# A change to a kernel

A Trainium2 kernel in raw Bass. Each change is traced through the code before it is run; then its result is given, and at the end why.

## The inputs

From the reference program:

~~~python
D_MODEL = 1024
BATCH = 1
SEQ = 512
DEPTH = 2
GRID_W = 64
CTX_LEN = 256
EPS = 1e-6
A_HEADS = 4
A_QK_DIM = 64
A_V_DIM = 2 * A_QK_DIM
B_HEADS = 8
B_HEAD_DIM = 64
A_Q_W = A_HEADS * 2 * A_QK_DIM
A_V_W = A_HEADS * A_V_DIM
B_W = B_HEADS * B_HEAD_DIM
ATTN_SPLITS = [A_Q_W, 2 * A_Q_W, 2 * A_Q_W + A_V_W, 2 * A_Q_W + A_V_W + B_W, 2 * A_Q_W + A_V_W + 2 * B_W]
ATTN_IN_W = 2 * A_Q_W + A_V_W + 3 * B_W
ATTN_OUT_W = A_V_W + B_W
Q_BLOCK = 128
NA_ROWS = 8
NA_COLS = 16
ROPE_BASE = 10000.0
CHUNK = 128
C_GROUPS = 8
C_WIDTH = D_MODEL
C_GROUP_W = C_WIDTH // C_GROUPS
PEER_HEADS = 8
N_KEYS = 128
N_EXPERTS = N_KEYS * N_KEYS
PEER_KEY_DIM = 256
PEER_HALF = PEER_KEY_DIM // 2
PEER_TOPK = 16
PEER_BLOCK = 128
N_ATTN_LAYERS = (DEPTH + 1) // 2
N_CHUNK_LAYERS = DEPTH // 2
kernel_name = "hybrid_diffattn_natten_chunkgmlp_peer_prefix"
_drawn_inputs = setup_inputs
def setup_inputs(seed: int = 0) -> dict:
    key = jax.random.key(seed)
    ks = jax.random.split(key, 26)
    D = D_MODEL
    La, Lc = N_ATTN_LAYERS, N_CHUNK_LAYERS
    def nrm(k, shape, s):
        return jax.random.normal(k, shape, jnp.float32) * s
    return {
        "x": nrm(ks[0], (BATCH, SEQ, D), 1.0),
        "c": nrm(ks[1], (BATCH, D), 1.0),
        "ctx": nrm(ks[2], (BATCH, CTX_LEN, D), 1.0),
        "c_ctx": nrm(ks[3], (D,), 1.0),
        "w_mod": nrm(ks[4], (DEPTH, D, 6 * D), D ** -0.5),
        "b_mod": nrm(ks[5], (DEPTH, 6 * D), 0.02),
        "attn_w_in": nrm(ks[6], (La, D, ATTN_IN_W), D ** -0.5),
        "attn_w_out": nrm(ks[7], (La, ATTN_OUT_W, D), ATTN_OUT_W ** -0.5),
        "lambda_q1": nrm(ks[8], (La, A_QK_DIM), 0.1),
        "lambda_k1": nrm(ks[9], (La, A_QK_DIM), 0.1),
        "lambda_q2": nrm(ks[10], (La, A_QK_DIM), 0.1),
        "lambda_k2": nrm(ks[11], (La, A_QK_DIM), 0.1),
        "subln_g": 1.0 + nrm(ks[12], (La, A_V_DIM), 0.05),
        "na_rpb": nrm(ks[13], (La, B_HEADS, 2 * NA_ROWS - 1, 2 * NA_COLS - 1), 0.5),
        "chunk_w_in": nrm(ks[14], (Lc, D, 2 * C_WIDTH), D ** -0.5),
        "chunk_b_in": nrm(ks[15], (Lc, 2 * C_WIDTH), 0.02),
        "chunk_ln_g": 1.0 + nrm(ks[16], (Lc, C_WIDTH), 0.05),
        "chunk_ln_b": nrm(ks[17], (Lc, C_WIDTH), 0.02),
        "chunk_w_s": nrm(ks[18], (Lc, C_GROUPS, CHUNK, CHUNK), CHUNK ** -0.5),
        "chunk_b_s": 1.0 + nrm(ks[19], (Lc, C_GROUPS, CHUNK), 0.05),
        "chunk_w_out": nrm(ks[20], (Lc, C_WIDTH, D), C_WIDTH ** -0.5),
        "peer_w_query": nrm(ks[21], (DEPTH, D, PEER_HEADS * PEER_KEY_DIM), D ** -0.5),
        "peer_sub_keys": nrm(ks[22], (DEPTH, PEER_HEADS, 2, N_KEYS, PEER_HALF), PEER_HALF ** -0.5),
        "peer_u": nrm(ks[23], (DEPTH, N_EXPERTS, D), D ** -0.5),
        "peer_v": nrm(ks[24], (DEPTH, N_EXPERTS, D), PEER_HEADS ** -0.5),
        "final_norm_g": 1.0 + nrm(ks[25], (D,), 0.05),
    }
def setup_inputs(seed=0):
    import zlib
    import numpy as np
    out = dict(_drawn_inputs(seed))
    spreads = {}
    factors = {'lambda_k1': 5.891, 'lambda_q2': 6.397, 'chunk_b_in': 3.39, 'chunk_ln_b': 4.607}
    for name, (base, spread) in spreads.items():
        noise = np.random.default_rng([zlib.crc32(name.encode()), seed]).standard_normal(out[name].shape)
        drawn = base * np.exp(spread * noise) if base else spread * noise
        out[name] = jnp.asarray(drawn.astype(out[name].dtype))
    for name, factor in factors.items():
        out[name] = (out[name] * factor).astype(out[name].dtype)
    return out
~~~

## The kernel

This version passes the check below. Parts that the changes do not touch are left out, as marked.

~~~python
import math
from contextlib import ExitStack
import numpy as np
import concourse.bass as bass
from concourse import mybir
F32 = mybir.dt.float32
F32R = mybir.dt.float32r
BF16 = mybir.dt.bfloat16
F16 = mybir.dt.float16
U32 = mybir.dt.uint32
ACT = mybir.ActivationFunctionType
ALU = mybir.AluOpType
AX = mybir.AxisListType.X
P = 128
D = 1024
KT = D // P
T = 512
TT = T // P
# ... lines 19 to 25 left out
HA, HB, DH = 4, 8, 64
QK_SCALE = DH ** -0.5
LAM_INIT = 0.8 - 0.6 * math.exp(-0.3 * 0)
EPS = 1e-6
PH, NKEY, TOPK = 8, 128, 16
HP = 2 * PH
# ... lines 32 to 66 left out
    def __init__(self, eng, sem, start=0):
        self.eng, self.sem, self.n = eng, sem, start
# ... lines 69 to 72 left out
def backbone(nc, a, out):
    with ExitStack() as ctx:
        def sb(name, kib, shape, dt=F32):
            return nc.alloc_sbuf_tensor_at(name, shape, dt, offset=BASE + int(kib * 1024))
        def sem(name):
            return ctx.enter_context(nc.semaphore(name))
        hT = sb("hT", 0, [P, KT, T])
        mods = sb("mods", 16, [P, DEPTH, 6 * KT, 2])
        ones = sb("ones", 16.75, [P, P])
        ident = sb("ident", 17.25, [P, P])
# ... lines 83 to 88 left out
        roots = sb("roots", 20, [P, 2, TT])
# ... lines 90 to 125 left out
        inhi = [sb(f"inhi{n}", at, [P, CW], F32R) for n, at in enumerate((124, 126, 202, 204))]
# ... lines 127 to 130 left out
        btab = [sb(f"btab{n}", at, [P, 2, 16, GRID_W]) for n, at in enumerate((40, 174))]
# ... lines 132 to 135 left out
        ATbuf = [sb(f"ATbuf{n}", at, [P, 2 * TK]) for n, at in enumerate((120, 48))]
        Abuf = [sb(f"Abuf{n}", at, [P, 2 * TK]) for n, at in enumerate((126, 194))]
# ... lines 138 to 143 left out
        lng = sb("lng", 40, [P, D])
        lnb = sb("lnb", 44, [P, D])
        bsb = sb("bsb", 48, [P, KT, P])
        wsT = sb("wsT", 52, [P, KT, P])
        bvrow = sb("bvrow", 56, [1, D])
        bvlo = sb("bvlo", 56, [1, D], F32R)
        bvhi = sb("bvhi", 65, [1, D], F32R)
# ... lines 151 to 155 left out
        vsb = sb("vsb", 72, [P, TT, D])
        yT = sb("yT", 88, [P, KT, T])
        uT = sb("uT", 104, [P, KT, T])
        xhi = sb("xhi", 40, [P, KT, T], F32R)
        xlo = sb("xlo", 56, [P, KT, T], F32R)
        Uraw = [sb(f"Uraw{n}", 72 + 8 * n, [P, KT, 2 * P]) for n in range(3)]
        Ulo = [sb(f"Ulo{n}", 72 + 8 * n, [P, KT, 2 * P], F32R) for n in range(3)]
        Uhi = [sb(f"Uhi{n}", 96 + 4 * n, [P, KT, P], F32R) for n in range(3)]
# ... lines 164 to 170 stand in the diff
        aidx = sb("aidx", 188, [P, NPK], U32)
        picked = sb("picked", 188.5, [P, PH, TOPK])
        row_no = sb("row_no", 22.625, [P, 1])
        act_st = [sb("act_st0", 196, [P, T]), sb("act_st1", 20, [P, T])]
# ... lines 175 to 178 left out
        ghi = sb("ghi", 88, [P, KT, T], F32R)
        glo = sb("glo", 24, [P, KT, T], F32R)
        yhi = sb("yhi", 24, [P, KT, T], F32R)
        ylo = sb("ylo", 88, [P, KT, T], F32R)
        mixhi = [[sb(f"mixhi{part}_{n}", at, [P, CW], F32R) for n, at in enumerate(places)]
                 for part, places in enumerate(((72, 74, 104, 106), (120, 122, 124, 126)))]
# ... lines 185 to 191 left out
        Ahot = [sb(f"Ahot{n}", at, [P, 2, TOK, P], F16) for n, at in enumerate((148, 156, 180))]
        Bhot = [sb(f"Bhot{n}", at, [P, TOK, P], F16) for n, at in enumerate((154, 162, 184))]
# ... lines 194 to 209 left out
        Vraw = [sb(f"Vraw{n}", at, [P, D]) for n, at in enumerate((108, 112, 84, 196, 200))]
        Vhi = [sb(f"Vhi{n}", at, [P, D], F32R) for n, at in enumerate((116, 120, 88))]
        Vlo = [sb(f"Vlo{n}", at, [P, D], F32R) for n, at in enumerate((124, 128, 92))]
        act = [sb(f"act{n}", at, [P, TD]) for n, at in enumerate((132, 80, 82, 72))]
        Gin = [sb(f"Gin{n}", at, [P, NCHT, NGRP, CHT]) for n, at in enumerate((166, 96))]
# ... lines 215 to 220 left out
        ps = ctx.enter_context(nc.psum_tensor("ps", [P, 8, T], F32))
        def scores_of(u):
            b = 3 * (u % 2)
            return ps[:, b:b + 3, :].rearrange("p b n -> p (b n)").rearrange("p (m k) -> p m k", m=2)
# ... lines 225 to 231 left out
        W_IN = 0
# ... lines 233 to 239 left out
        slot_of, landed_by, before = [], [], []
        taken = [[] for _ in range(RING + 1)]
        for n, (kind, layer, c) in enumerate(chunks):
# ... lines 243 to 250 left out
        IN_BANKS = 6
# ... lines 252 to 261 left out
        def columns(c, f, x, xl):
            lo = ring_lo[slot_of[W_IN + c]]
# ... lines 264 to 268 left out
        def tokens(c, x, xl, tt):
            lo = ring_lo[slot_of[W_IN + c]]
            cols = slice(tt * P, (tt + 1) * P)
            def operands(k):
                w = inhi[(c * KT + k) % 4][:, :]
                return (x[:, k, cols], w), (xl[:, k, cols], w), (x[:, k, cols], lo[:, k, :])
            return operands
        for c, (name, dst) in enumerate((("rope", qaT), ("rope", kaT), ("v", va), ("copy", qbT), ("copy", kbT),
                                         ("v", vb))):
            if name == "v":
                for tt in range(KK):
                    x, xl, at = (xinhi, xinlo, tt) if tt < TT else (xchi, xclo, tt - TT)
                    use = in_bank()
                    bank = ps[:, use % IN_BANKS, :]
                    in_job(c, use, bank, tokens(c, x, xl, at))
                    in_evicted("copy", use, dst[:, tt, :], bank)
                continue
            for f in range(4):
                use = in_bank()
                bank = ps[:, use % IN_BANKS, :]
                in_job(c, use, bank, columns(c, f, xinhi, xinlo))
                in_evicted(name, use, dst[:, f, 0:T], bank)
            if c in (1, 4):
                for pair in range(2):
                    use = in_bank()
                    bank = ps[:, use % IN_BANKS, :]
                    for f in range(2):
                        in_job(c, use, bank[:, f * TC:(f + 1) * TC], columns(c, 2 * pair + f, xchi, xclo), f)
                    in_evicted("copy", use, dst[:, 2 * pair:2 * pair + 2, T:TK],
# ... lines 298 to 300 left out
        def in_read(i):
            c, k = i // KT, i % KT
            return (in_used, c * (KT - 1) + k + 1) if k < KT - 1 else (proj_mm, sum(job[0] <= c for job in in_jobs))
# ... lines 304 to 307 left out
        modall_in = [sem(f"modall_in{c}") for c in range(2 * D // CW)]
# ... lines 309 to 313 left out
        def first_bank(i):
            return ps[:, 7 if i >= 2 else 5, :]
# ... lines 316 to 323 left out
        sq_ready = sem("sq_ready")
        sq_used = sem("sq_used")
        sq_paired = sem("sq_paired")
        sq_summed = sem("sq_summed")
# ... lines 328 to 334 stand in the diff
        spread_mm = sem("spread_mm")
        orms_ready = sem("orms_ready")
        var_ready = sem("var_ready")
        std_ready = sem("std_ready")
        rinv_ready = sem("rinv_ready")
        x_scaled = sem("x_scaled")
        x_ready = sem("x_ready")
# ... lines 342 to 387 left out
        mix_used = sem("mix_used")
# ... lines 389 to 392 left out
        x_split = sem("x_split")
# ... lines 394 to 413 left out
        v_mm = sem("v_mm")
# ... lines 415 to 444 left out
        def pieces(u):
            return ((0, 4), (4, KK)) if maps(u) == 1 else ((0, 4), (4, 8), (8, 2 * KK))
        def turned_before(u):
            return sum(len(pieces(w)) for w in range(max(u, 0)))
# ... lines 449 to 456 stand in the diff
        NORM_BANK = [6, 6, 0, 2, 0, 2]
        SPLIT_AS = {0: (xinhi, xinlo), 1: (xchi, xclo), 2: (xhi, xlo), 3: (ghi, glo), 4: (xhi, xlo)}
        MIX = [(W_OUT, h_mm, 4), (W_OUT + 1, h_mm, KT), (W_GIN, v_mm, TT), (W_GIN + 1, v_mm, 2 * TT),
               (W_GIN + 2, u_mm, 4), (W_GIN + 3, u_mm, KT), (W_GOUT, h_mm, KT + 4), (W_GOUT + 1, h_mm, 2 * KT)]
# ... lines 461 to 466 left out
        def mix_read(i):
            g, k = i // KT, i % KT
            return (mix_used, g * (KT - 1) + k + 1) if k < KT - 1 else MIX[g][1:]
# ... lines 470 to 472 left out
        NQ1 = 3
        def qhi_of(layer, n):
            return qhi_first[layer][n] if n < NQ1 else qhi_ring[n % 6]
        def query_bank(n):
            return ps[:, (2, 3, 1, 0)[n] if n < 4 else 2 + n % 2, :]
        R_BANK = 6
        def pair_of(m):
            return m // 2 % 3, slice(m % 2 * P, m % 2 * P + P)
        def up_bank(m):
            return ps[:, m % 2, :]
        def hot_bank(half):
            return ps[:, 2 + half % 4, :]
        def down_bank(d):
            return ps[:, (d + 2) % KT, :]
# ... lines 487 to 493 left out
        def chunk_used(n):
            kind, layer, c = chunks[n]
            if kind == "attn_in":
                return proj_mm, sum(job[0] <= c for job in in_jobs)
# ... lines 498 to 501 left out
            if kind == "query":
                return q_mm, layer * HP + 4 * (c + 1)
            return (v_mm, TT * (c + 1)) if c < 2 else (u_mm, 4 * (c - 1))
        block = ctx.enter_context(nc.Block())
        @block.sync
        def _(sp):
            sp.dma_start(cond[:, :, :], a["cond"]).then_inc(consts_in, 16)
            sp.dma_start(bmod[:, :, :], a["b_mod"]).then_inc(consts_in, 16)
            sp.dma_start(ones[:, :], a["ones"]).then_inc(consts_in, 16)
            sp.dma_start(ident[:, :], a["ident"]).then_inc(consts_in, 16)
# ... lines 512 to 558 left out
            sp.wait_ge(mix_used, 1)
# ... lines 560 to 593 left out
            def peer_loads(layer):
                def load_U(pair):
                    if pair >= 3:
                        sp.wait_ge(up_mm, layer * NT + 2 * (pair - 2))
                    sp.dma_start(Uraw[pair % 3][:, :, :], a["UT"][layer, pair]).then_inc(U_in[pair % 3], 16)
# ... lines 599 to 654 left out
        def _(act_e):
# ... lines 656 to 663 left out
            def stats(n, while_added=None, while_summed=None):
# ... lines 665 to 667 left out
                for k in range(KT):
                    if k == 2 and while_added is not None:
                        while_added()
                    if n >= 2:
                        added, count = ((h_added, n_mixer[0]), (dn_added, n_peer[0]),
                                        (h_added, n_mixer[1]), (dn_added, n_peer[1]))[n - 2]
                        act_e.wait_ge(added, count - KT + k + 1)
                    nc.scalar.activation(squares(n, k), src[:, k, :], ACT.Square).then_inc(sq_ready, 1)
                if while_summed is not None:
                    while_summed()
                act_e.wait_ge(ms_ready, n + 1)
                if n >= 2:
                    nc.scalar.activation(roots[:, 0, :], roots[:, 0, :], ACT.Sqrt).then_inc(rms_ready, 1)
                else:
                    nc.scalar.activation(RINV[n][:, 0:width], RINV[n][:, 0:width], ACT.Sqrt).then_inc(rms_ready, 1)
            def shift(n):
                src, width, dst, layer, sh, sc, who = NORMS[n]
                for k in range(KT):
                    act_e.wait_ge(x_scaled, n * KT + k + 1)
                    to = SPLIT_AS[n][0] if n in SPLIT_AS else dst
                    nc.scalar.activation(to[:, k, :], dst[:, k, :], ACT.Identity,
                                         bias=mods[:, layer, sh + k, who:who + 1]).then_inc(x_ready, 1)
# ... lines 690 to 697 left out
            def row_to_sbuf(n):
                act_e.wait_ge(row_mm, n + 1)
                nc.scalar.copy(modrow[:, n, :], ps[0:2, n, :]).then_inc(row_out, 1)
# ... lines 701 to 785 left out
            def split_query(layer, n):
# ... lines 787 to 790 left out
                if 3 <= n < 6:
                    act_e.wait_ge(x_split, (2 * layer + 1) * KT)
                elif n >= 6:
                    act_e.wait_ge(q_mm, layer * HP + max(NQ1, n - 5))
# ... lines 795 to 798 left out
            def peer_route(layer):
# ... lines 800 to 804 left out
                def split_U(m):
                    slot, cols = pair_of(m)
                    act_e.wait_ge(U_in[slot], 16 * sum(w % 3 == slot for w in range(m // 2 + 1))
# ... lines 808 to 872 left out
            def v_out(c):
                for tt in range(TT):
                    act_e.wait_ge(v_mm, c * TT + tt + 1)
                    nc.scalar.activation(vsb[:, tt, c * CW:(c + 1) * CW], ps[:, c * TT + tt, :],
                                         ACT.Gelu_apprx_tanh).then_inc(v_gelu, 1)
            def u_out(c):
                for f in range(4 * c, 4 * c + 4):
                    act_e.wait_ge(u_mm, f + 1)
                    nc.scalar.activation(uT[:, f, :], ps[:, f, :], ACT.Gelu_apprx_tanh,
                                         bias=bu[:, f:f + 1]).then_inc(u_gelu, 1)
# ... lines 883 to 905 left out
            norm(4, lambda: queries(1, 0, NQ1))
# ... lines 907 to 910 left out
        def _(pe):
            def chunk_landed(n):
                pe.wait_ge(w_in[slot_of[n]], landed_by[n])
            def modulation(i):
# ... lines 915 to 917 left out
                for j in range(4):
                    col = (4 * i + j) * 2
                    mm = nc.tensor.matmul(ps[:, 7, col:col + 1], macc[:, i % 2, j * P:(j + 1) * P],
                                          ones[:, 0:1], start=True, stop=True)
                mm.then_inc(mod_mm, 1)
            def modulation_rows(n):
                i = FIRST_ORDER[n]
                pe.wait_ge(modall_in[i], 16)
                for k in range(KT):
                    if k == 2 and n > 0:
                        modulation_columns(n - 1)
                    mm = nc.tensor.matmul(ps[0:2, n, :], condS[:, k, :], modall[:, i, k, :],
                                          start=(k == 0), stop=(k == KT - 1))
                mm.then_inc(row_mm, 1)
            def modulation_columns(n):
                i = FIRST_ORDER[n]
                pe.wait_ge(row_out, n + 1)
                for j in range(4):
                    mm = nc.tensor.transpose(first_bank(i)[:, (4 * i + j) * 2:(4 * i + j) * 2 + 2],
                                             modrow[:, n, j * P:(j + 1) * P], ident[0:2, 0:2])
                mm.then_inc(mod_mm, 1)
            def norm(n):
                pe.wait_ge(sq_added, n + 1)
                nc.tensor.matmul(ps[:, NORM_BANK[n], 0:NORMS[n][1]], ones[:, :], squares(n, 0), start=True, stop=True
# ... lines 942 to 962 stand in the diff
            norm(0)
            modulation_rows(1)
            pe.wait_ge(ms_ready, 1)
            norm(1)
# ... lines 967 to 969 left out
            def rotate(rope):
                pe.wait_ge(rope_raw, rope + 1)
                at_least(pe, rope_out, rope)
                nc.tensor.matmul(ps[:, IN_BANKS, :], rot[:, :], ropes[rope], start=True, stop=True
                                 ).then_inc(rope_mm, 1)
            for i in range(NIN * KT):
# ... lines 976 to 981 left out
                for job_c, use, bank, operands, shared in in_jobs:
                    if job_c != c:
                        continue
                    if k == 0 and shared != 1 and use >= IN_BANKS:
                        kind, count = bank_user[use - IN_BANKS]
                        pe.wait_ge(rope_raw if kind == "rope" else proj_out, count)
                    if k == 0 and shared == 0:
                        nc.tensor.matmul(ps[:, use % IN_BANKS, :], zero_row[:, :],
                                         zero_row[:, 0:1].to_broadcast([1, T]), start=True, stop=False)
                    for n, (w, x) in enumerate(operands(k)):
                        mm = nc.tensor.matmul(bank, w, x, start=(shared is None and k == 0 and n == 0),
# ... lines 993 to 1004 left out
            pe.wait_ge(proj_out, sum(e[0] == "copy" for e in in_evict))
            pe.wait_ge(rope_out, 2 * HA)
            def scores(u):
# ... lines 1008 to 1010 left out
                for m, c0, c1 in ((0, 0, T), (1, 0, TC), (1, TC, TK), (0, T, TK)):
                    lo = DH * m
                    if (m, c1) == (0, TK):
                        pe.wait_ge(bank_shared, u + 1)
                    mm = nc.tensor.matmul(scores_of(u)[:, m, c0:c1], q[lo:lo + DH, h, qt * P:(qt + 1) * P],
                                          kx[lo:lo + DH, h, c0:c1], start=True, stop=True)
# ... lines 1017 to 1019 left out
            def turn(u, n):
# ... lines 1021 to 1023 left out
                for b in range(b0, b1):
                    mm = nc.tensor.transpose(turned[:, (b - b0) * P:(b - b0 + 1) * P],
                                             Abuf[u % 2][:, b * P:(b + 1) * P], ident[:, :])
# ... lines 1027 to 1045 left out
            def square_sum(u):
                pe.wait_ge(osq_ready, u + 1)
                nc.tensor.matmul(osums[:, u:u + 1], osq[:, u % 2, :], ones[:, 0:1], start=True, stop=True
                                 ).then_inc(osum_mm, 1)
            def spread_roots(u):
                pe.wait_ge(o_out, u - 1)
                pe.wait_ge(spread_ready, NORM_AT[u] + 1)
                nc.tensor.matmul(ps[:, 7, :], ones[:, :], rspread[:, :], start=True, stop=True).then_inc(spread_mm, 1)
            scores(0)
            scores(1)
            for u in range(NU + 1):
# ... lines 1057 to 1064 left out
                if u in NORM_AT:
                    spread_roots(u)
                if u < NU:
                    turn(u, 0)
# ... lines 1069 to 1077 stand in the diff
                        for i, (w, x) in enumerate(tile(g, k, j)):
                            mm = nc.tensor.matmul(bank, w, x, start=(k == 0 and i == 0),
                                                  stop=(k == KT - 1 and i == 2 and bias is None))
                        if k == KT - 1:
                            if bias is not None:
                                mm = bias(g, bank)
                            mm.then_inc(sem, 1)
                    if k < KT - 1:
                        mm.then_inc(mix_used, 1)
                    if after is not None:
                        after(k)
            def weights_still(hi, lo):
                def tile(g, k, j):
                    cols = slice(j * P, j * P + P)
                    r = mix_row(g * KT + k)
                    whi, wlo = mixhi_of(g * KT + k)[:, cols], ring_lo[mix_slot(g * KT)][:, r, cols]
                    return (whi, hi[:, r, :]), (whi, lo[:, r, :]), (wlo, hi[:, r, :])
                return tile
            def tokens_still(hi, lo):
                def tile(g, k, j):
                    rows = slice(j * P, j * P + P)
                    whi, wlo = mixhi_of(g * KT + k)[:, :], ring_lo[mix_slot(g * KT)][:, k, :]
                    return (hi[:, k, rows], whi), (lo[:, k, rows], whi), (hi[:, k, rows], wlo)
                return tile
            def v_bias(g, bank):
# ... lines 1103 to 1106 left out
            def peer_route(layer):
                def key_scores(n):
                    i = layer * HP + n
                    pe.wait_ge(q_out, i + 1)
                    at_least(pe, S_ready, i - 1)
                    for r in range(TT):
# ... lines 1113 to 1130 stand in the diff
                for n in range(NQ1, HP):
                    i = layer * HP + n
                    pe.wait_ge(U_split, layer * (HP + REST_AT) + n + 1)
                    if n >= 4:
                        pe.wait_ge(q_out, i - 1)
                    for k in range(KT):
                        mm = query(n, k)
# ... lines 1138 to 1141 left out
                def turn_picks(r):
# ... lines 1143 to 1145 left out
                    for n in range(4):
                        mm = nc.tensor.transpose(ps[:, 6 + r % 2, n * P:(n + 1) * P],
                                                 pick[r][:, n, :, :].rearrange("p h k -> p (h k)"), ident[:, :])
                    mm.then_inc(pickT_mm, 1)
                def up(m):
# ... lines 1151 to 1157 left out
                    for k in range(KT):
                        hi, lo = Uhi[(HP + m) % 3][:, k, :], Ulo[slot][:, k, cols]
                        for j, (w, x) in enumerate(((hi, xhi), (hi, xlo), (lo, xhi))):
# ... lines 1161 to 1181 left out
            def peer_dense(layer):
                pe.wait_ge(G_out, (layer + 1) * TD // 4)
                pe.wait_ge(pickT_out, (layer + 1) * RD)
                for m in range(NT):
# ... lines 1186 to 1188 left out
                    for d in range(KT):
# ... lines 1190 to 1192 left out
                        for j, (w, x) in enumerate(((Vhi, Hhi), (Vhi, Hlo), (Vlo, Hhi))):
                            mm = nc.tensor.matmul(down_bank(d)[:, P:T], w[m % 3][:, cols], x[m % 3][:, :],
                                                  start=(m == 0 and j == 0), stop=(m == NT - 1 and j == 2))
                        if m == NT - 1:
                            if d == 0:
                                pe.wait_ge(acc_done, (layer + 1) * NPK)
                            mm = nc.tensor.transpose(down_bank(d)[:, 0:P], acc[:, cols], ident[:, :])
# ... lines 1200 to 1202 left out
                for j in range(len(SUMMED)):
# ... lines 1204 to 1207 left out
            def late_sums(n):
                for j in range(2, len(SUMMED)):
                    square_sums(n, j)
                spread_norm(n)
            mix_products(0, o_split, 0, weights_still(ohi, olo), h_mm)
            mix_products(1, o_split, 0, weights_still(ohi, olo), h_mm, None, early_sums(2))
            late_sums(2)
            peer_route(0)
# ... lines 1216 to 1222 stand in the diff
            pe.wait_ge(v_normed, TT)
            pe.wait_ge(u_gelu, KT - 2)
            for g in range(KT):
                at_least(pe, y_ready, g - 1)
                for tt in range(TT):
                    mm = nc.tensor.matmul(ps[:, 4 + g % 2, tt * P:(tt + 1) * P], vsb[:, tt, g * P:(g + 1) * P],
                                          wsT[:, g, :], start=True, stop=True)
                mm.then_inc(sv_mm, 1)
            for g in range(6, 8):
                if g == 7:
                    pe.wait_ge(y_ready, KT)
                mix_products(g, y_split, 0, weights_still(yhi, ylo), h_mm, None, early_sums(4) if g == 7 else None)
# ... lines 1235 to 1238 left out
        def _(pool):
# ... lines 1240 to 1244 left out
                                            mixhi_of(i)[:, :].bitcast(F32), ALU.subtract).then_inc(mix_split, 1)
            def pair(n, k):
                pool.wait_ge(sq_ready, n * KT + k + 2)
# ... lines 1248 to 1258 stand in the diff
                                            qhi_of(layer, n)[:, :, :].bitcast(F32), ALU.subtract
                                            ).then_inc(U_split, 1)
                for m in range(REST_AT):
# ... lines 1262 to 1266 left out
            def peer_rows(layer):
# ... lines 1268 to 1281 left out
                    pool.wait_ge(act_stored[n], 16 * (layer + 1) * NT // 2)
                for p in range(TOPK):
                    gather_act(p)
                for p in range(NPK):
# ... lines 1286 to 1292 stand in the diff
            peer_rows(0)
            mix_rest(2 * KT, 6 * KT + 4)
            for k in range(KT):
                pool.wait_ge(y_hi, k + 1)
# ... lines 1297 to 1302 left out
        def _(dve):
            step = Chain(dve, dve_step)
            def modulation(layer, n0, n1, who):
# ... lines 1306 to 1308 left out
                bank = first_bank(n0 // 4) if first else ps[:, 7, :]
                sums = bank[:, col + 2 * n0:col + 2 * n1].rearrange("p (n w) -> p n w", w=2)[:, :, 0:who]
                step(nc.vector.scalar_tensor_tensor(
                    out=mods[:, layer, n0:n1, 0:who], in0=sums, scalar=1.0 if first else float(D),
                    in1=bmod[:, layer, n0:n1].unsqueeze(2).to_broadcast([P, n1 - n0, who]),
                    op0=ALU.mult, op1=ALU.add))
                for sc in (sc1, sc2):
                    if n0 <= sc < n1:
                        step(nc.vector.tensor_scalar(mods[:, layer, sc:sc + KT, 0:who],
                                                     mods[:, layer, sc:sc + KT, 0:who], 1.0, None, ALU.add))
# ... lines 1319 to 1335 stand in the diff
                    ins = nc.vector.tensor_tensor(squares(n, 0), squares(n, 0), squares(n, k), ALU.add)
                    if k < KT - 1:
                        step(ins)
                ins.then_inc(sq_added, 1)
                dve.wait_ge(sq_used, n + 1)
                nc.vector.tensor_scalar(inv[:, 0:width], ps[:, NORM_BANK[n], 0:width], EPS, None, ALU.add
                                        ).then_inc(ms_ready, 1)
                dve.wait_ge(rms_ready, n + 1)
                nc.vector.reciprocal(inv[:, 0:width], inv[:, 0:width]).then_inc(rinv_ready, 1)
            def rest_of_x(n, k, done=xin_split):
                _, _, dst, layer, sh, _, who = NORMS[n]
                hi, lo = SPLIT_AS[n]
                dve.wait_ge(x_ready, n * KT + k + 1)
                nc.vector.scalar_tensor_tensor(out=lo[:, k, :], in0=dst[:, k, :],
                                               scalar=mods[:, layer, sh + k, who:who + 1],
                                               in1=hi[:, k, :].bitcast(F32), op0=ALU.add, op1=ALU.subtract
                                               ).then_inc(done, 1)
            def scaled(n):
                src, width, dst, layer, sh, sc, who = NORMS[n]
                if n >= 2:
                    dve.wait_ge(rspread_mm, n - 1)
                    inv = ps[:, R_BANK, :]
# ... lines 1358 to 1361 left out
                for k in range(KT):
                    scale = fing[:, k:k + 1] if sc is None else mods[:, layer, sc + k, who:who + 1]
                    nc.vector.scalar_tensor_tensor(out=dst[:, k, :], in0=src[:, k, :], scalar=scale,
                                                   in1=inv, op0=ALU.mult, op1=ALU.mult).then_inc(x_scaled, 1)
                    if split and k >= 1:
                        rest_of_x(n, k - 1, x_split)
                if split:
                    rest_of_x(n, KT - 1, x_split)
            def sum_part(m):
# ... lines 1371 to 1377 left out
                for k in range(rows):
                    w, c = modw[mslot[m]][:, k, :], condS[:, part * rows + k, 0:1]
                    if part == 0 and k == 0:
                        ins = nc.vector.tensor_scalar(macc[:, i % 2, :], w, c, None, ALU.mult)
                    else:
                        ins = nc.vector.scalar_tensor_tensor(out=macc[:, i % 2, :], in0=w, scalar=c,
                                                             in1=macc[:, i % 2, :], op0=ALU.mult, op1=ALU.add)
# ... lines 1385 to 1412 left out
            for i in range(NIN * KT):
# ... lines 1414 to 1421 left out
                if i - 1 in ROPE_AT:
# ... lines 1423 to 1426 left out
                    nc.vector.tensor_tensor(ropes[rope], ropes[rope], ropetmp[:, :], ALU.add).then_inc(rope_out, 1)
# ... lines 1428 to 1441 left out
            def maxima(u):
# ... lines 1443 to 1460 left out
                nc.vector.tensor_scalar(nmx[:, j:j + 2], mx[:, j:j + 2], -QK_SCALE, None,
                                        ALU.mult).then_inc(nmax_ready, 1)
            def probabilities(u):
# ... lines 1464 to 1474 left out
                if kind == "diff":
                    to = Abuf[u % 2][:, 0:TK]
                    last = nc.vector.scalar_tensor_tensor(out=to, in0=Ebuf[:, (j + 1) % 4, :], scalar=nlr[:, u:u + 1],
                                                          in1=Ebuf[:, j % 4, :], op0=ALU.mult, op1=ALU.add)
                else:
                    for m in range(2):
                        last = nc.vector.tensor_scalar(Abuf[u % 2][:, m * TK:(m + 1) * TK], Ebuf[:, (j + m) % 4, :],
                                                       rz[:, j + m:j + m + 1], None, ALU.mult)
                last.then_inc(probs_ready, 1)
            def mean_squares():
                dve.wait_ge(osum_mm, HEAD_END)
                z0 = zs[:, 0:2 * HEAD_END:2]
                step(nc.vector.scalar_tensor_tensor(out=oms[:, 1, :], in0=z0, scalar=EPS, in1=z0,
                                                    op0=ALU.mult, op1=ALU.mult))
                nc.vector.scalar_tensor_tensor(out=oms[:, 0, :], in0=osums, scalar=float(D // P), in1=oms[:, 1, :],
                                               op0=ALU.mult, op1=ALU.add).then_inc(oms_ready, 1)
            def spread(h):
                roots = oms[:, 0, h * TT:(h + 1) * TT].unsqueeze(2).to_broadcast([P, TT, P])
                nc.vector.tensor_tensor(rspread[:, :].rearrange("p (r t) -> p r t", r=TT), roots,
                                        ident[:, :].unsqueeze(1).to_broadcast([P, TT, P]), ALU.mult
                                        ).then_inc(spread_ready, 1)
            def normed(h):
                dve.wait_ge(spread_mm, h + 1)
                nc.vector.scalar_tensor_tensor(out=oT[:, h, :], in0=oT[:, h, :], scalar=subg8[:, :],
                                               in1=ps[:, 7, :], op0=ALU.mult, op1=ALU.mult).then_inc(o_normed, 1)
# ... lines 1500 to 1507 left out
            for u in range(NU):
# ... lines 1509 to 1511 left out
                if u == INV_AT:
                    dve.wait_ge(orms_ready, 1)
                    step(nc.vector.reciprocal(oms[:, 0, :], oms[:, 1, :]))
# ... lines 1515 to 1528 left out
            def add_projection(layer):
                for f in range(KT):
                    dve.wait_ge(h_mm, layer * KT + f + 1)
# ... lines 1532 to 1537 stand in the diff
            def peer_route(layer):
                def picks(r):
                    chosen = pick[r]
                    carry_wait()
# ... lines 1542 to 1563 left out
                    for a0, a1, nb in ((0, FULL, TOPK), (FULL, TOPK, SHORT)):
                        shape = [P, PH, a1 - a0, nb]
                        c0 = 0 if a0 == 0 else FULL * TOPK
                        last = nc.vector.tensor_tensor(
                            cand[:, 0, :, c0:c0 + (a1 - a0) * nb].rearrange("p h (a b) -> p h a b", b=nb),
                            topv[:, :, 0, a0:a1].unsqueeze(3).to_broadcast(shape),
                            topv[:, :, 1, 0:nb].unsqueeze(2).to_broadcast(shape), ALU.add)
# ... lines 1571 to 1577 left out
                    step(nc.vector.scalar_tensor_tensor(
                        out=rank[:, 0, :, :], in0=shifted[:, 1, :, :], scalar=float(FULL - FULL * TOPK // SHORT),
                        in1=shifted[:, 0, :, :], op0=ALU.add, op1=ALU.max))
                    step(nc.vector.tensor_scalar(rank[:, 1, :, :], rank[:, 0, :, :], float(SHORT),
                                                 float(FULL * (TOPK - SHORT)), ALU.mult, ALU.add))
                    step(nc.vector.scalar_tensor_tensor(
                        out=rank[:, 1, :, :], in0=rank[:, 0, :, :], scalar=float(TOPK), in1=rank[:, 1, :, :],
                        op0=ALU.mult, op1=ALU.min))
                    step(nc.vector.tensor_tensor(rank[:, 1, :, :], candi[:, :, :], rank[:, 1, :, :], ALU.subtract))
                    shape = [P, PH, TOPK, TOPK]
                    for half, keys in enumerate((key1[:, :, :], chosen[:, 2, :, :])):
                        step(nc.vector.tensor_tensor(eq[:, :, :, :],
                                                     iota16[:, :].unsqueeze(1).unsqueeze(1).to_broadcast(shape),
# ... lines 1591 to 1598 left out
                    if r == 0:
# ... lines 1600 to 1603 left out
                        nc.vector.tensor_scalar(aidx[:, :].rearrange("p (h k) -> p h k", h=PH), key1[:, :, :],
                                                float(T), row_no[:, 0:1], ALU.mult, ALU.add).then_inc(idx_ready, 1)
# ... lines 1606 to 1694 left out
            def peer_dense(layer):
# ... lines 1696 to 1699 left out
                def gated(m):
# ... lines 1701 to 1704 left out
                    nc.vector.tensor_tensor(Hf[m % 2][:, :].rearrange("p (c t) -> p c t", t=CHT),
                                            act[m % 4][:, :].rearrange("p (c t) -> p c t", t=CHT),
                                            Gin[q % 2][:, :, m % NGRP, :], ALU.mult).then_inc(H_step, 1)
                def rounded(m):
# ... lines 1709 to 1745 left out
                for d in range(KT):
                    dve.wait_ge(dn_last, layer * KT + d + 1)
                    nc.vector.scalar_tensor_tensor(out=hT[:, d, :], in0=down_bank(d),
                                                   scalar=mods[:, layer, g2 + d, 0:1], in1=hT[:, d, :],
                                                   op0=ALU.mult, op1=ALU.add).then_inc(dn_added, 1)
# ... lines 1751 to 1767 left out
            nc.vector.tensor_scalar(rstd[:, 0, :], bnag[:, :, 1], EPS, None, ALU.add).then_inc(var_ready, 1)
            dve.wait_ge(std_ready, 1)
            step(nc.vector.reciprocal(rstd[:, 1, :], rstd[:, 0, :]))
            for tt in range(TT):
# ... lines 1772 to 1774 left out
                nc.vector.tensor_tensor(row, row, lnb[:, :], ALU.add).then_inc(v_normed, 1)
            dve.wait_ge(u_gelu, KT)
            for g in range(KT):
# ... lines 1778 to 1782 left out
                nc.vector.tensor_tensor(yT[:, g, :], svb[:, g % 2, :], uT[:, g, :], ALU.mult).then_inc(y_ready, 1)
# ... lines 1784 to 1853 left out
~~~

## The check

Each version is built for the chip and then run in the instruction-level simulator with its race detector on. The run must end, and the outputs must be finite and agree with the reference within bounds. A version can fail by a data race, a semaphore race, a deadlock, NaN or inf, wrong values, a read of memory that it has not written, or a refusal by the build. The simulator fills memory that was never written with NaN and refuses most reads of bytes that still belong to an earlier tile.

## Change 1, to the kernel above

~~~diff
--- before.py
+++ after.py
@@ -164,7 +164,6 @@
         qhi_first = [[sb(f"qhi{layer}_{n}", at, [P, KT, P], F32R) for n, at in enumerate(places)]
                      for layer, places in enumerate(((112, 116, 96), (112, 116, 104)))]
         qhi_ring = [sb(f"qhi{n}", at, [P, KT, P], F32R) for n, at in enumerate((96, 100, 104, 28, 32, 36))]
-        rdiag = sb("rdiag", 108, [P, TT, P])
         vrow = [sb(f"vrow{n}", at, [P, D]) for n, at in enumerate((60, 64, 68, 182))]
         acc = sb("acc", 74, [P, D])
         eidx = sb("eidx", 187.5, [P, NPK], U32)
@@ -328,7 +327,8 @@
         sq_added = sem("sq_added")
         ms_ready = sem("ms_ready")
         rms_ready = sem("rms_ready")
-        rdiag_ready = sem("rdiag_ready")
+        root_ready = sem("root_ready")
+        sq_joined = sem("sq_joined")
         rspread_mm = sem("rspread_mm")
         oms_ready = sem("oms_ready")
         spread_ready = sem("spread_ready")
@@ -449,8 +449,12 @@
         sh1, sc1, g1, sh2, sc2, g2 = [KT * n for n in range(6)]
         NORMS = [(hT, T, xm, 0, sh1, sc1, 0), (ctxT, TC, xc, 0, sh1, sc1, 1), (hT, T, xm, 0, sh2, sc2, 0),
                  (hT, T, xm, 1, sh1, sc1, 0), (hT, T, xm, 1, sh2, sc2, 0), (hT, T, xm, None, None, None, 0)]
-        PAIRS = (0, 2, 4)
-        SUMMED = (0, 2, 4, 6, 7)
+        SUMMED = (0, 2, 4, 6)
+        POOL_PAIRS = {2: 0, 3: 2, 4: 0, 5: 2}
+        def paired(n, j):
+            if j < POOL_PAIRS[n]:
+                return sq_paired, sum(POOL_PAIRS[w] for w in range(2, n)) + j + 1
+            return sq_joined, sum(len(SUMMED) - POOL_PAIRS[w] for w in range(2, n)) + j - POOL_PAIRS[n] + 1
         def squares(n, k):
             return sq8[n % 2][k][:, :] if n >= 2 else NORMS[n][2][:, k, :]
         RINV = [rinv, rinvc, rinv, rinv, rinv, rinv]
@@ -942,21 +946,20 @@
                                  ).then_inc(sq_used, 1)
             def square_sums(n, j):
                 k = SUMMED[j]
-                if k in PAIRS:
-                    pe.wait_ge(sq_paired, (n - 2) * len(PAIRS) + j + 1)
-                else:
-                    pe.wait_ge(sq_ready, n * KT + k + 1)
+                pe.wait_ge(*paired(n, j))
                 sums = ps[:, NORM_BANK[n], 0:TT]
                 if j == 0:
                     nc.tensor.matmul(sums, zero_row[:, :], zero_row[:, 0:TT], start=True, stop=False)
                 for r in range(TT):
                     mm = nc.tensor.matmul(sums[:, r:r + 1], squares(n, k)[:, r * P:(r + 1) * P], ones[:, 0:1],
-                                          start=False, stop=(k == KT - 1 and r == TT - 1))
+                                          start=False, stop=(j == len(SUMMED) - 1 and r == TT - 1))
                 mm.then_inc(sq_summed, 1)
             def spread_norm(n):
-                pe.wait_ge(rdiag_ready, n - 1)
-                nc.tensor.matmul(ps[:, R_BANK, :], ones[:, :], rdiag[:, :, :].rearrange("p r t -> p (r t)"),
-                                 start=True, stop=True).then_inc(rspread_mm, 1)
+                pe.wait_ge(root_ready, n - 1)
+                for r in range(TT):
+                    mm = nc.tensor.matmul(ps[:, R_BANK, r * P:(r + 1) * P], roots[:, 1, r:r + 1].to_broadcast([P, P]),
+                                          ident[:, :], start=True, stop=True)
+                mm.then_inc(rspread_mm, 1)
             pe.wait_ge(consts_in, 64)
             pe.wait_ge(cond_ready, 1)
             modulation_rows(0)
@@ -1069,9 +1072,21 @@
                 if u >= 1:
                     av(u - 1)
             pe.wait_ge(o_out, NU)
-            def mix_products(g, ready, count, tile, sem, bias=None, after=None):
+            def mix_products(g, ready, count, tile, sem, bias=None, after=None, rounded=None):
                 for k in range(KT):
                     pe.wait_ge(mix_split, g * KT + k + 1)
+                    if rounded is not None and k < KT - 1:
+                        pe.wait_ge(x_ready, rounded + k + 1)
+                        for j in range(4):
+                            for i in (0, 2):
+                                w, x = tile(g, k, j)[i]
+                                nc.tensor.matmul(ps[:, g % 2 * 4 + j, :], w, x, start=(k == 0 and i == 0), stop=False)
+                        pe.wait_ge(ready, count + k + 1)
+                        for j in range(4):
+                            w, x = tile(g, k, j)[1]
+                            mm = nc.tensor.matmul(ps[:, g % 2 * 4 + j, :], w, x, start=False, stop=False)
+                        mm.then_inc(mix_used, 1)
+                        continue
                     pe.wait_ge(ready, count + k + 1)
                     for j in range(4):
                         bank = ps[:, g % 2 * 4 + j, :]
@@ -1113,18 +1128,23 @@
                         mm = nc.tensor.matmul(ps[:, 4 + n % 2, r * P:(r + 1) * P], qT[n % 2][:, r * P:(r + 1) * P],
                                               keysT[:, n, :], start=True, stop=True)
                     mm.then_inc(score_done, 1)
-                def query(n, k):
+                def query(n, k, terms=(0, 2, 1)):
                     slot, cols = query_tile(layer, n)
                     hi, lo = qhi_of(layer, n)[:, k, :], ring_lo[slot][:, k, cols]
-                    for j, (w, x) in enumerate(((hi, xhi), (hi, xlo), (lo, xhi))):
+                    pairs = ((hi, xhi), (hi, xlo), (lo, xhi))
+                    for j in terms:
+                        w, x = pairs[j]
                         mm = nc.tensor.matmul(query_bank(n), w, x[:, k, :],
-                                              start=(k == 0 and j == 0), stop=(k == KT - 1 and j == 2))
+                                              start=(k == 0 and j == 0), stop=(k == KT - 1 and j == 1))
                     return mm
                 pe.wait_ge(U_split, layer * (HP + REST_AT) + NQ1)
                 for k in range(KT):
+                    pe.wait_ge(x_ready, (2 * layer + 2) * KT + k + 1)
+                    for n in range(NQ1):
+                        query(n, k, (0, 2))
                     pe.wait_ge(x_split, 2 * layer * KT + k + 1)
                     for n in range(NQ1):
-                        mm = query(n, k)
+                        mm = query(n, k, (1,))
                         if k == KT - 1:
                             mm.then_inc(q_mm, 1)
                 pe.wait_ge(keys_in, 16 * (layer + 1))
@@ -1216,7 +1236,8 @@
             peer_dense(0)
             pe.wait_ge(gl_in, 16 * 5)
             for g in range(2, 4):
-                mix_products(g, x_split, KT, tokens_still(ghi, glo), v_mm, v_bias)
+                mix_products(g, x_split, KT, tokens_still(ghi, glo), v_mm, v_bias,
+                             rounded=3 * KT if g == 2 else None)
             for g in range(4, 6):
                 pe.wait_ge(v_gelu, TT * (g - 3))
                 mix_products(g, x_split, KT, weights_still(ghi, glo), u_mm)
@@ -1248,11 +1269,7 @@
                 nc.gpsimd.tensor_tensor(squares(n, k), squares(n, k), squares(n, k + 1), ALU.add
                                         ).then_inc(sq_paired, 1)
             def peer_rests(layer):
-                pair(2 * layer + 2, 0)
                 for n in range(HP):
-                    if n == NQ1:
-                        pair(2 * layer + 2, 2)
-                        pair(2 * layer + 2, 4)
                     pool.wait_ge(U_hi, layer * NW + n + 1)
                     slot, cols = query_tile(layer, n)
                     nc.gpsimd.tensor_tensor(ring_lo[slot][:, :, cols], ring[slot][:, :, cols],
@@ -1286,7 +1303,7 @@
                     gather_V(p)
                     if p + TOPK < NPK:
                         gather_act(p + TOPK)
-                for k in PAIRS:
+                for k in SUMMED[0:2]:
                     pair(2 * layer + 3, k)
             mix_rest(0, 2 * KT)
             peer_rests(0)
@@ -1319,17 +1336,21 @@
             def norm(n):
                 stats(n)
                 scaled(n)
+            def join(n, j):
+                k = SUMMED[j]
+                dve.wait_ge(sq_ready, n * KT + k + 2)
+                nc.vector.tensor_tensor(squares(n, k), squares(n, k), squares(n, k + 1), ALU.add
+                                        ).then_inc(sq_joined, 1)
             def stats(n):
                 width, inv = NORMS[n][1], RINV[n]
                 if n >= 2:
+                    for j in range(2, len(SUMMED)):
+                        join(n, j)
                     dve.wait_ge(sq_summed, (n - 1) * len(SUMMED))
-                    nc.vector.tensor_scalar(roots[:, 0, :], ps[:, NORM_BANK[n], 0:TT], EPS, 1.0 / (D * D),
-                                            ALU.add, ALU.mult).then_inc(ms_ready, 1)
+                    nc.vector.tensor_scalar(roots[:, 0, :], ps[:, NORM_BANK[n], 0:TT], EPS, None, ALU.add
+                                            ).then_inc(ms_ready, 1)
                     dve.wait_ge(rms_ready, n + 1)
-                    step(nc.vector.reciprocal(roots[:, 1, :], roots[:, 0, :]))
-                    nc.vector.tensor_tensor(rdiag[:, :, :], roots[:, 1, :].unsqueeze(2).to_broadcast([P, TT, P]),
-                                            ident[:, :].unsqueeze(1).to_broadcast([P, TT, P]), ALU.mult
-                                            ).then_inc(rdiag_ready, 1)
+                    nc.vector.reciprocal(roots[:, 1, :], roots[:, 0, :]).then_inc(root_ready, 1)
                     return
                 for k in range(1, KT):
                     dve.wait_ge(sq_ready, n * KT + k + 1)
@@ -1532,6 +1553,9 @@
                     nc.vector.scalar_tensor_tensor(out=hT[:, f, :], in0=ps[:, f, :],
                                                    scalar=mods[:, layer, g1 + f, 0:1], in1=hT[:, f, :],
                                                    op0=ALU.mult, op1=ALU.add).then_inc(h_added, 1)
+                    if f == 3:
+                        for j in range(2):
+                            join(2 * layer + 2, j)
                 dve.wait_ge(h_added, (layer + 1) * KT)
             def carry_wait():
                 nc.vector.memset(carrier[:, :], 0.0)
~~~

### Trace

1. The hunks in order.
- `rdiag` (SBUF at 108 KiB) goes.
- Semaphores: `rdiag_ready` goes, `root_ready` and `sq_joined` come, a net of one more.
- `PAIRS` goes, `SUMMED` becomes (0, 2, 4, 6), and `POOL_PAIRS` and `paired(n, j)` are new.
- PE `square_sums` waits on `paired` and stops at j = 3.
- `spread_norm` becomes four matmuls into bank 6, reading `roots[:, 1, r:r+1]` broadcast and `ident`.
- `mix_products` gains `rounded`.
- `query` gains `terms`. The first three queries are split by an `x_ready` wait.
- g = 2 uses `rounded=3 * KT`.
- Pool loses its pairs in `peer_rests` and does two in `peer_rows`.
- DVE gains `join`. `stats` drops the 1/(D*D) factor and `rdiag`. `add_projection` joins twice after f = 3.

2. Pair bookkeeping: which engine sums which pair?
- n=2: `POOL_PAIRS` is 0, so j=0..3 wait `sq_joined` 1..4. DVE produces two after f=3 of layer 0 and two in `stats(2)`.
- n=3: j=0,1 wait `sq_paired` 1,2, and j=2,3 wait `sq_joined` 4+0+1=5 and 6.
- n=4: 4+2+j+1 gives 7..10. DVE gives two in `add_projection(1)` and two in `stats(4)`.
- n=5: `sq_paired` 3,4, then `sq_joined` 10+1=11 and 12.
- Pool: `for k in SUMMED[0:2]: pair(2 * layer + 3, k)` gives k=0,2 at n=3, then at n=5, so 1,2 then 3,4.
- Each semaphore has one incrementing engine. The totals 12 and 4 match, and every square 0..7 is in exactly one pair.

3. Does `join` read finished squares? It waits `sq_ready` at n*KT+k+2; for n=2, k=6 that is 24, the eighth square of n=2. ACT increments in order. PE reads `squares(n, k)` only after `sq_joined` or `sq_paired`. Reuse of the same parity two norms later stands behind `sq_summed`, then `ms_ready`, which ACT waits for. The odd squares are read only by joins or pairs that precede those sums, so they are covered too. The placement of `sq8` is left out, but any overwriter ordered after the sums is ordered after the joins.

4. Can the join after f=3 hang?
- j=1 needs `sq_ready` n*8+4. ACT squares k=2,3 need `h_added` of 3 and 4, which DVE issued before the join.
- ACT first runs `while_added()` at k==2, whose caller is printed for n=4 as `queries(1, 0, NQ1)`.
- Could that callback need DVE work past f=3? DVE's f=4 waits `h_mm` 5, which PE gives only at the end of the second group. Both early sums sit inside that group, since `late_sums` starts at j=2.
- In the passing kernel the j=1 sum waited Pool's second pair, which was placed after three `U_hi` waits, hence after the callback. The callback therefore already had to finish with only four projections added.
- DVE blocking at that point adds no new edge to a cycle. The body of `early_sums` is left out. No cycle appears.

5. `stats(2)` waits for squares 4..7 after all eight `h_added`, then for `sq_summed` (n-1)*4 = 4. PE's `late_sums` gives sums 3 and 4. For n=3 the count is 8, for n=4 12, for n=5 16. Each n adds four, so the counts are right.

6. Removed Pool waits: was another hazard guarded by them? The first removed pair implied `h_added` of 2. Rests n=0..2 wait `U_hi`, produced by ACT. For n=4 the printed callback runs after the k=0,1 squares, so the same fact is implied; the n=2 call is left out. The later pairs implied six projections, but rest n=3 waits `U_hi` 4, and `split_query` for n=3 waits `x_split` of (2*layer+1)*KT, a later event. In `peer_rows(0)` the dropped third pair is followed by `mix_rest`, which follows ACT's roundings. Nothing printed loses an order.

7. Scale: `modulation` multiplies by `float(D)` sums made with `ones`, so `ones` holds 1/D and the sums are mean squares. Formerly (ms+eps)/D², root, reciprocal gave D/rms, and the `ones` product restored 1/rms. Now ms+eps gives 1/rms directly. The new matmul yields out[m, n] = sum over p of roots[p, 1, r] * ident[p, n] = roots[n, 1, r]: column r*128+n gets token r*128+n's value on all partitions. With r=0..3, columns 0..511 of bank 6 are written. The values agree.

8. Legality of that matmul: stationary [128,128] fp32 with step 0 in the free dimension, moving `ident` fp32, output 128 columns in one bank. Partitions come from dim 0 with an ordinary step. The Trainium skill ("PSUM — Partial Sum Buffer") says `first_mm` clears bits and not data, so four closed groups in bank 6 keep their earlier columns.

9. PE now reads `roots`, which shares 20 KiB with `act_st1`. Could ACT's store buffer overwrite it early? That staging belongs to peer work whose results need `up_mm`, and those matmuls follow `spread_norm` on PE. The Trainium skill ("TensorE: Matmul & The Clock Gate") says matmuls complete in program order. The ACT lines are left out, but an activation value cannot precede its up product. In the other direction DVE already wrote both halves of `roots` here. The next DVE write of `roots[:, 1, :]` follows `rspread_mm`, waited in `scaled`.

10. Split queries, layer 0: `x_ready` 17+k is n=2, square with `shift(2)`; `x_split` is k+1. For layer 1 they are 33+k and 17+k. Terms 0 and 2 read `xhi` only, term 1 reads `xlo`. For k=0 the first term has start=True in banks 2, 3, 1. For k=7 the j==1 term is last and carries stop and `q_mm`. The default order (0, 2, 1) also ends in j=1. The bank occupants f=1..3 are evicted: `x_ready` descends from complete `h_added`. Norm bank 0 and `R_BANK` 6 are distinct from these.

11. g=2 with `rounded`: `x_ready` 24+k+1 is n=3, whose hi is `ghi`. Tile entries 0 and 2 of `tokens_still` use `hi`; entry 1 uses `lo` after `x_split` KT+k+1. Trips k=0..6 each increment `mix_used` once, as `mix_read` expects. k=7 falls to the old path with bias, stop and `v_mm`. Banks 0..3 last held down products and norm sums (bank 2), all read before `root_ready`. DVE reading bank 6 meets no PE write. Since `x_ready` always precedes its `x_split`, the extra wait cannot close a cycle.

12. Dropping `rdiag` frees space, and no printed reader of it or of `PAIRS` remains. Whether the net extra semaphore meets the limit cannot be counted from the printed lines.

13. Weighing: no fault was found. The riskiest new access is DVE's join inside `add_projection`, closed by `dve.wait_ge(sq_ready, n * KT + k + 2)` and by the old second Pool pair already having required ACT's callback that early. What remains open is the left-out `early_sums` and callbacks. The forecast is that the check will be passed.

Verdict before the run: it passes the check (chance of passing: 84 in 100).

### Result

The version passed the check. It also gave the right result on a Trainium2 chip.

## Why change 1 passed

A near version deadlocked:

~~~text
DeadlockException: Deadlock detected!
simulate(): machine quiescent with 62 timeline(s) still parked — deadlock:
  core 0 I-26435: parked on SemWait { wait: SyncWait { sync_type: semaphore, id: 227, ant_name: Some("U_hi"), wait_mode: sem_ge_imm, wait_value: Some(4), wait_reg: None }, receive_overhead_ns: 35 }
  core 0 I-29793: parked on SemWait { wait: SyncWait { sync_type: semaphore, id: 129, ant_name: Some("sq_summed"), wait_mode: sem_ge_imm, wait_value: Some(4), wait_reg: None }, receive_overhead_ns: 11 }
[cut]
~~~

From that version to this one:

~~~diff
--- before.py
+++ after.py
@@ -1345,5 +1345,4 @@
                 width, inv = NORMS[n][1], RINV[n]
                 if n >= 2:
-                    dve.wait_ge(sq_summed, (n - 1) * len(SUMMED))
                     for j in range(2, len(SUMMED)):
                         join(n, j)
~~~

The easiest place to break is `stats(n)` for n ≥ 2. DVE both makes pair sums there and waits for PE's sums of them.

For n=2, `POOL_PAIRS[2]` is 0, so `square_sums` waits on `sq_joined` 1 to 4. `add_projection` gives 1 and 2. Only `join(n, j)` for j=2,3 in `stats` gives 3 and 4.

PE increments `sq_summed` once per sum, so it can show at most 2 before those joins. The version keeps them ahead of `dve.wait_ge(sq_summed, (n - 1) * len(SUMMED))`, which asks for 4.

The near version had that wait ahead of the join loop too. DVE then waits for sums that PE cannot make until DVE joins. The message shows `sq_summed` parked at wait value 4, which is this wait at n=2.

The `U_hi` wait of 4 is likely downstream. Pool's rest for n=3 needs ACT's fourth split, and that waits `x_split` of `(2 * layer + 1) * KT`, which is 8. DVE's `scaled(2)`, after the stuck `stats`, produces it.

The rule comes from the code and the message: a wait must not precede, on its own in-order queue, the increments that its count depends on. The earlier two joins hold as well: their `sq_ready` counts, 18 and 20 at n=2, need only squares 0 to 3, whose projections DVE has already added.

The trace in hindsight. Steps 2 and 5 decided it. Step 2 ties sums j=2,3 of n=2 to `sq_joined` 3 and 4, and step 5 puts the joins before the wait for `sq_summed` 4. Step 5 does not say that the reverse order would deadlock, and step 13 names the join in `add_projection` as the riskiest access, while the near version broke in `stats`.

Step 4 rested on the left-out body of `early_sums` and on the callback for n=2. Step 9 rested on left-out ACT lines, and step 12 left the semaphore total open. The simulator pass settles these for the build and the simulated run. The right result on a Trainium2 chip is separate evidence for that run.

To carry over. When part of a producer's work moves onto the engine that also waits for the final count, list which increments that count needs. Check that every one issued by that engine stands before the wait, for the first trip's real numbers.
